# A change to a kernel

A Trainium2 kernel in Tile. Each change is traced through the code before it is run; then its result is given, and at the end why.

## The inputs

From the reference program:

~~~python
D_MODEL = 1024
BATCH = 1
SEQ = 2048
DEPTH = 1
DEC_BATCH = 8
DEC_SEQ = 8
PAST_LEN = 16384
PAGE_SIZE = 128
D_PLE = 256
CONF_WIDTH = D_MODEL // 2
CONF_K = 31
DN_HEADS = 4
DN_HEAD_DIM = 128
DN_WIDTH = DN_HEADS * DN_HEAD_DIM
DN_CONV_K = 4
MIX_WIDTH = CONF_WIDTH + DN_WIDTH
IN_COLS = 2 * CONF_WIDTH + 4 * DN_WIDTH + 2 * DN_HEADS
D_FF = 2816
FFN_CONV_K = 3
CHUNK = 64
EPS = 1e-6
kernel_name = 'hybrid_conformer_gdn_step'
_drawn_inputs = setup_inputs
def setup_inputs(seed: int = 0) -> dict:
    key = jax.random.key(seed)
    ks = jax.random.split(key, 32)
    nrm = lambda k, shape, s=1.0: jax.random.normal(k, shape, jnp.float32) * s
    gain = lambda k, shape: 1.0 + 0.02 * jax.random.normal(k, shape, jnp.float32)
    dt = jnp.exp(jax.random.uniform(ks[20], (DEPTH, DN_HEADS), jnp.float32, np.log(1e-3), np.log(1e-1)))
    return {
        'x_prompt': nrm(ks[0], (BATCH, SEQ, D_MODEL)),
        'x_sample': nrm(ks[1], (DEC_BATCH, DEC_SEQ, D_MODEL)),
        'p_prompt': nrm(ks[2], (DEPTH, BATCH, SEQ, D_PLE)),
        'p_sample': nrm(ks[3], (DEPTH, DEC_BATCH, DEC_SEQ, D_PLE)),
        'state_conf_buf': nrm(ks[4], (DEPTH, DEC_BATCH, CONF_K - 1, CONF_WIDTH), 0.5),
        'state_dn_conv_buf': nrm(ks[5], (DEPTH, DEC_BATCH, DN_CONV_K - 1, 3 * DN_WIDTH)),
        'state_dn_S': nrm(ks[6], (DEPTH, DEC_BATCH, DN_HEADS, DN_HEAD_DIM, DN_HEAD_DIM)),
        'state_ffn_buf': nrm(ks[7], (DEPTH, DEC_BATCH, FFN_CONV_K - 1, 2 * D_FF)),
        'norm_mix_g': gain(ks[8], (DEPTH, D_MODEL)),
        'w_in': nrm(ks[9], (DEPTH, D_MODEL, IN_COLS), D_MODEL ** -0.5),
        'conf_dw_w': nrm(ks[10], (DEPTH, CONF_K, CONF_WIDTH), CONF_K ** -0.5),
        'conf_dw_b': nrm(ks[11], (DEPTH, CONF_WIDTH), 0.01),
        'conf_ln_g': gain(ks[12], (DEPTH, CONF_WIDTH)),
        'conf_ln_b': nrm(ks[13], (DEPTH, CONF_WIDTH), 0.02),
        'dn_conv_w': nrm(ks[14], (DEPTH, DN_CONV_K, 3 * DN_WIDTH), DN_CONV_K ** -0.5),
        'dn_a_log': jnp.log(jax.random.uniform(ks[15], (DEPTH, DN_HEADS), jnp.float32, 1.0, 16.0)),
        'dn_dt_bias': dt + jnp.log(-jnp.expm1(-dt)),
        'dn_norm_g': gain(ks[16], (DEPTH, DN_HEAD_DIM)),
        'w_out': nrm(ks[17], (DEPTH, MIX_WIDTH, D_MODEL), MIX_WIDTH ** -0.5),
        'norm_ffn_g': gain(ks[18], (DEPTH, D_MODEL)),
        'w_up': nrm(ks[19], (DEPTH, D_MODEL, 2 * D_FF), D_MODEL ** -0.5),
        'ffn_conv_w': nrm(ks[21], (DEPTH, FFN_CONV_K, 2 * D_FF), FFN_CONV_K ** -0.5),
        'ffn_conv_b': nrm(ks[22], (DEPTH, 2 * D_FF), 0.01),
        'w_down': nrm(ks[23], (DEPTH, D_FF, D_MODEL), D_FF ** -0.5),
        'w_ple': nrm(ks[24], (DEPTH, D_PLE, D_MODEL), D_PLE ** -0.5),
        'w_ple_gate': nrm(ks[25], (DEPTH, D_MODEL, D_MODEL), D_MODEL ** -0.5),
        'norm_final_g': gain(ks[26], (D_MODEL,)),
    }
def setup_inputs(seed=0):
    import zlib
    import numpy as np
    out = dict(_drawn_inputs(seed))
    spreads = {}
    factors = {'conf_dw_b': 7.29,
     'conf_ln_g': 6.374,
     'conf_ln_b': 7.336,
     'dn_norm_g': 7.175,
     'norm_ffn_g': 2.908,
     'ffn_conv_b': 8.0,
     'norm_final_g': 2.788}
    for name, (base, spread) in spreads.items():
        noise = np.random.default_rng([zlib.crc32(name.encode()), seed]).standard_normal(out[name].shape)
        drawn = base * np.exp(spread * noise) if base else spread * noise
        out[name] = __import__('jax').numpy.asarray(drawn.astype(out[name].dtype))
    for name, factor in factors.items():
        out[name] = (out[name] * factor).astype(out[name].dtype)
    return out
~~~

## The kernel

This version passes the check below. Parts that the changes do not touch are left out, as marked.

~~~python
from contextlib import ExitStack
import concourse.bass as bass
import concourse.tile as tile
from concourse import mybir
from concourse.masks import make_identity
from concourse._compat import with_exitstack
F32 = mybir.dt.float32
F32R = mybir.dt.float32r
I32 = mybir.dt.int32
AF = mybir.ActivationFunctionType
ALU = mybir.AluOpType
PSUM = bass.MemoryType.PSUM
DRAM = bass.MemoryType.DRAM
P = 128
D = 1024
KD = D // P
SEQ = 2048
NSQ = 8
LSQ = 8
NSAM = NSQ * LSQ
H = 4
CW = 512
FT = 22
# ... lines 24 to 26 left out
NTS = (2, 3, 3, 3, 3, 2)
NPASS = len(NTS)
NTM = max(NTS)
NMAX = max(n * P + (NSAM if i == NPASS - 1 else 0) for i, n in enumerate(NTS))
RSQ = 20
# ... lines 32 to 39 stand in the diff
    ctx: ExitStack,
    tc: tile.TileContext,
    x_prompt, x_sample, p_prompt, p_sample, st_conf, st_dn, st_S, st_ffn,
    norm_mix_g, w_in, conf_dw_w, conf_dw_b, conf_ln_g, conf_ln_b, dn_conv_w, dn_a_log, dn_dt_bias,
    dn_norm_g, w_out, norm_ffn_g, w_up, ffn_conv_w, ffn_conv_b, w_down, w_ple, w_ple_gate, norm_final_g,
    y_prompt, y_sample, o_conf_p, o_dn_p, o_S_p, o_ffn_p, o_conf_s, o_dn_s, o_S_s, o_ffn_s,
):
    nc = tc.nc
    V, A, G, T, SY = nc.vector, nc.scalar, nc.gpsimd, nc.tensor, nc.sync
    cpool = ctx.enter_context(tc.tile_pool(name="cpool", bufs=1))
    big = ctx.enter_context(tc.tile_pool(name="big", bufs=1))
    wp = ctx.enter_context(tc.tile_pool(name="wp", bufs=2))
    rp = ctx.enter_context(tc.tile_pool(name="rp", bufs=2))
    dp = ctx.enter_context(tc.tile_pool(name="dp", bufs=2))
    pg = ctx.enter_context(tc.tile_pool(name="pg", bufs=3, space=PSUM))
    pm = ctx.enter_context(tc.tile_pool(name="pm", bufs=2, space=PSUM))
    pd = ctx.enter_context(tc.tile_pool(name="pd", bufs=3, space=PSUM))
    dr = ctx.enter_context(tc.tile_pool(name="dr", bufs=2, space=DRAM))
    hw = ctx.enter_context(tc.tile_pool(name="hw", bufs=1, space=DRAM))
    uid = [0]
    def nm(s):
        uid[0] += 1
        return f"{s}_{uid[0]}"
    def const(shape, dt=F32, name="c"):
        return cpool.tile(shape, dt, tag=name, name=name)
    def bank():
        return pm.tile([P, 512], F32, tag="m", name=nm("m"))
    def dbank():
        return pd.tile([P, 512], F32, tag="d", name=nm("d"))
    def gbank():
        return pg.tile([P, 512], F32, tag="g", name=nm("g"))
    def bc(ap, n, axis):
        s = list(ap.shape)
        s.insert(axis, n)
        return ap.unsqueeze(axis).to_broadcast(s)
    def mm(out, lhsT, rhs, start, stop, skip=True):
        T.matmul(out, lhsT=lhsT, rhs=rhs, start=start, stop=stop, skip_group_check=skip)
    def trn(out, in_):
# ... lines 78 to 84 stand in the diff
        else:
            e.tensor_scalar(out=out, in0=in0, scalar1=s1, scalar2=s2, op0=op0, op1=op1)
    def tt(e, out, a, b, op):
        e.tensor_tensor(out=out, in0=a, in1=b, op=op)
    def act(out, in_, f=AF.Copy, **kw):
        A.activation(out, in_, f, **kw)
    MUL, ADD, SUB, MAX = ALU.mult, ALU.add, ALU.subtract, ALU.max
    ident = const([P, P], name="ident")
# ... lines 93 to 110 left out
    one1 = const([P, P], name="one1")
    V.memset(one1, 1.0)
    def xio(name, shape=(P, D)):
        return wp.tile(list(shape), F32, tag="xio", name=nm(name), bufs=3)
    def raw_tile(name, shape=(P, KD, P)):
        return wp.tile(list(shape), F32, tag="xio", name=nm(name), bufs=3)
    def t_tile(name="t"):
        return rp.tile([P, NMAX], F32, tag="t", name=nm(name), bufs=3)
    def r_tile(tag, w=NMAX, dt=F32):
        return rp.tile([P, w], dt, tag=tag, name=nm(tag), bufs=3)
    def srow_tile():
        return rp.tile([P, NSQ, 38], F32, tag="srow", name=nm("srow"), bufs=2)
    def h_tile(name="h"):
        return rp.tile([P, 512], F32, tag="h", name=nm(name), bufs=2)
    def pair(tag, bufs, dt=F32):
        return dp.tile([P, 2, P], dt, tag=tag, name=nm(tag), bufs=bufs)
    def load_T(name, rows, ncol, dst=None):
        R = sum(r.shape[0] for r in rows)
        nb = ncol // P
# ... lines 130 to 132 left out
        for c0 in range(0, ncol, D):
# ... lines 134 to 148 left out
    W = {}
# ... lines 150 to 167 left out
    cfh = const([P, 4, 30 + NSAM], name="cfh")
# ... lines 169 to 174 left out
    def staged(items, stages, stagger=1):
        st = [dict() for _ in items]
        out = []
        for tick in range((len(items) - 1) * stagger + len(stages)):
            for i, it in enumerate(items):
                k = tick - i * stagger
                if 0 <= k < len(stages):
                    out.append((tick, lambda f=stages[k], a=st[i], it=it: f(a, *it)))
        return out
    def run(thunks):
        for _, f in thunks:
            f()
    def split(src, hi, lo, hi_e="a", lo_e="g"):
        if hi_e == "a":
            act(hi, src)
# ... lines 190 to 196 stand in the diff
        w = w_tile()
        if key in halves:
            SY.dma_start(w.bitcast(F32), halves[key])
        else:
# ... lines 201 to 210 stand in the diff
        return ready.pop(0)
    def cols(w, c):
        return w.rearrange("(k p) c -> p k c", p=P)[:, :, c:c + P]
    def load_w(name, *at):
        key = (name, *at)
        if name == "ba":
            return ba_weights()
        if name == "down":
            nk = min(FG, FT - at[0])
            w = KD // nk * P
            rows = w_down[0, at[0] * P:(at[0] + nk) * P, :].rearrange("(k p) c -> p k c", p=P)
            return wblock(key, rows[:, :, at[1] * w:(at[1] + 1) * w], nk=nk)
        w = dict(w_in=w_in, w_out=w_out, w_up=w_up, w_gate=w_ple_gate)[name][0]
        return wblock(key, cols(w, at[0]), lo_e="v" if name in ("w_in", "w_out") and at[0] // P % 2 else "g")
    def gemm(ps, w, m, nk):
        whi, wlo = w
        mhi, mlo = m
        for k in range(nk):
# ... lines 229 to 237 stand in the diff
            k *= d
        t = dp.tile([P, RSQ if tag == "r" else 4], F32, tag=tag + "t", name=nm("rt"), bufs=2)[:p, :k]
        xh = dp.tile([P, RSQ if tag == "r" else 4], F32, tag=tag + "x", name=nm("rx"), bufs=2)[:p, :k]
        if len(x.shape) == 3:
            t, xh = (a.rearrange("p (i j) -> p i j", j=x.shape[2]) for a in (t, xh))
        ts(V, t.bitcast(I32), x.bitcast(I32), 1, ALU.arith_shift_right)
        ts(V, y.bitcast(I32), t.bitcast(I32), -1.0, MUL, float(0x5F3759DF), ADD)
        ts(V, xh, x, -0.5, MUL)
        for _ in range(3):
# ... lines 247 to 256 left out
    def token_rs(acc, q):
        ps = bank()
        for i, (t, c0, L) in enumerate(q.tiles):
            mm(ps[:L, t:t + 1], acc[:, c0:c0 + L], one1[:, 0:1], i == 0, i == len(q.tiles) - 1)
        v = dp.tile([P, 8], F32, tag="var", name=nm("var"), bufs=2)
        rs = dp.tile([P, 8], F32, tag="rsv", name=nm("rsv"), bufs=2)
# ... lines 263 to 274 left out
        for off, q0, ln in seg(q):
# ... lines 276 to 286 left out
    def make_pass(ip):
        q = Pass()
        q.ip = ip
        q.t0 = sum(NTS[:ip]) * P
        q.nt = NTS[ip]
        q.np = q.nt * P
        q.sam = ip == NPASS - 1
        q.n = q.np + (NSAM if q.sam else 0)
        q.tiles = [(t, t * P, P) for t in range(q.nt)] + ([(q.nt, q.np, NSAM)] if q.sam else [])
        return q
    def load_x(q, c0, L):
        xt = xio("xt")
        SY.dma_start(xt[:L], x_prompt[0, q.t0 + c0:q.t0 + c0 + L, :] if L == P else
# ... lines 300 to 308 stand in the diff
            for half in range(2):
                act(dbank()[:L], s["xt"][:L, half * 512:half * 512 + 512], AF.Square, accum_out=sx[:L, half:half + 1])
            v, rs = (dp.tile([P, 1], F32, tag="sy", name=nm("sy"), bufs=2) for _ in range(2))
            tt(V, v[:L], sx[:L, 0:1], sx[:L, 1:2], ADD)
            ts(V, v[:L], v[:L], 1.0 / D, MUL, EPS, ADD)
            rsqrt(rs[:L], v[:L])
            s["dg"] = dg = dp.tile([P, P], F32, tag="dg", name=nm("dg"), bufs=2)
            ts(V, dg[:L, :L], ident[:L, :L], rs[:L, 0:1], MUL)
        def turn(s, t, c0, L):
            xt = s["xt"]
            for half in range(2):
# ... lines 320 to 322 left out
                act(xt[:, half * 4 * L:(half + 1) * 4 * L], ps[:, :4 * L])
            SY.dma_start(q.xT[:, :, c0:c0 + L], xt[:, 0:KD * L].rearrange("p (b l) -> p b l", l=L))
        def bcast(s, t, c0, L):
            dg = s["dg"]
            ps = dbank()
            mm(ps[:, 0:L], one1[:L, :], dg[:L, :L], True, True)
            s["rb"] = dg[:, 0:L]
# ... lines 330 to 369 stand in the diff
                z.QKs = smb[:, 0:256].rearrange("p (h i) -> p h i", h=H)
                z.Ts = smb[:, 256:512].rearrange("p (h i) -> p h i", h=H)
            z.ssk, z.ssq, z.rk, z.irk = sm("ssk"), sm("ssq"), sm("rk"), sm("irk")
            G.memset(z.ssk, 1.0)
# ... lines 374 to 380 stand in the diff
            G.tensor_copy(row[:, 0:3], dnh[:, j, 0:3])
            if sam:
                G.tensor_copy(srow[:, :, 0:3], dnS[:, j, 4:28].rearrange("p (s r) -> p s r", r=3))
            ps = gbank()
            gemm_w(ps[:, :n], w, q.hT, 0, n)
            to_row(q, row, srow, 3, ps, lambda o, i, *a: act(o, i))
# ... lines 387 to 398 left out
        def dn_tail(j):
            if j < 8:
                y = z.qk[:, 4 + j if j < 4 else j - 4, :]
                ss = z.ssq if j < 4 else z.ssk
                ps = bank()
                sq = t_tile("sq")
                act(sq[:, :n], y[:, :n], AF.Square)
                for t, c0, L in tiles:
                    mm(ps[:L, t:t + 1], sq[:, c0:c0 + L], one1[:, 0:1], t == 0, t == len(tiles) - 1)
                V.tensor_copy(ss[:, 0:nt, j % 4], ps[:, 0:nt])
                if sam:
                    V.tensor_copy(ss[:NSAM, nt:nt + 1, j % 4], ps[:NSAM, nt:nt + 1])
            else:
                h, y = j - 8, z.y
                ps = bank()
                for t in range(nt):
                    trn(ps[:, t * P:(t + 1) * P], y[:, t * P:(t + 1) * P])
                tt(V, z.vtk[:, 0:nt, h * P:(h + 1) * P], ps[:, :nt * P].rearrange("p (t c) -> p t c", c=P),
                   bc(z.irk[:, 0:nt, h], P, 2), MUL)
                if sam:
                    ps = bank()
# ... lines 420 to 426 stand in the diff
            act(th[:, :n], ps[:, :n], AF.Tanh, scale=0.5)
# ... lines 428 to 437 stand in the diff
                for g in range(2):
                    SY.dma_start(st[:120, g], st_conf[0, 4 * g:4 * g + 4, :, b * P:(b + 1) * P].rearrange(
# ... lines 440 to 450 stand in the diff
            act(th[:, :n], pt[:, :n], AF.Tanh, scale=0.5)
            def put(o, i, off, ln):
                a = th[:, off:off + ln]
                stt(V, o, sv(a) if len(o.shape) == 3 else a, 1.0, i, ADD, MUL)
            to_row(q, row, srow, 30, z.pv, put)
            G.tensor_copy(cfh[:, b, 0:30], row[:, np_:np_ + 30])
            if sam:
                G.tensor_copy(sv(cfh[:, b, 30:30 + NSAM]), srow[:, :, 30:38])
        def conf_sam(b, t0):
            cfS, row, srow = W["cf"], z.rows[:, b, :], sr[b]
            ys = sv(row[:, 30 + np_:30 + n])
            win = raw_tile("win", (P, 4, NSQ, 31))
            for t in range(4):
                tt(V, win[:, t], srow[:, :, t0 + t:t0 + t + 31], bc(cfS[:, b, 0:31], NSQ, 1), MUL)
            V.tensor_reduce(out=ys[:, :, t0:t0 + 4].rearrange("p s t -> p t s"), in_=win,
                            axis=mybir.AxisListType.X, op=ADD)
            if t0:
                ts(V, row[:, 30 + np_:30 + n], row[:, 30 + np_:30 + n], cfS[:, b, 31:32], ADD)
        accs = {}
        def conv(b, t0, t1):
            cfS, row = W["cf"], z.rows[:, b, :]
            if t0 == 0:
                accs[b] = rp.tile([P, NMAX], F32, tag="cacc", name=nm("cacc"), bufs=1)[:, 0:np_]
            acc, o = accs[b], row[:, 30:30 + np_]
            for tap in range(t0, t1):
                w = cfS[:, b, tap:tap + 1]
                i, d = row[:, tap:tap + np_], o if tap == 30 else acc
                if tap == 0:
                    act(d, i, AF.Identity, scale=w, bias=cfS[:, b, 31:32])
# ... lines 480 to 491 stand in the diff
            G.memset(bt, 0.0)
            for t, c0, L in tiles:
                trn(ps[:L, t * 16:(t + 1) * 16], basb[:, c0:c0 + L])
# ... lines 495 to 502 stand in the diff
            xx = sm("xx")
            tt(V, xx, ba[:, :, 4:8], bc(W["dtb"], NG, 1), ADD)
            yy = sm("yy")
            ts(V, yy, xx, -1.0, MUL)
            tt(V, yy, yy, xx, MAX)
            act(yy, yy, AF.Exp, scale=-1.0)
            z.xx, z.yy = xx, yy
        def soft():
            xx, yy = z.xx, z.yy
            s1 = sm("s1")
            ts(V, s1, yy, 2.0, ADD)
            V.reciprocal(s1, s1)
# ... lines 515 to 530 stand in the diff
            grhs = flat(gg[:, 0:nt, :])
# ... lines 532 to 538 stand in the diff
                tt(V, gsel, bc(seqm, H, 2), bc(gg[:NSAM, nt, :], NSQ, 1), MUL)
                ps = bank()
                gs = gg[:NSAM, nt, :]
                mm(ps[:NSAM, 0:4], Us, gs, True, False)
                mm(ps[:NSAM, 4:8], Ls, gs, False, True)
                z.egs = dp.tile([NSAM, 2, H], F32, tag="egs", name=nm("egs"), bufs=1)
# ... lines 545 to 550 left out
        def k_norm(h0):
            def u(a):
                return a[:, :, h0:h0 + 2]
            ssk, rk, be, nb, irk, eg = z.ssk, z.rk, z.be, z.nb, z.irk, z.eg
            ts(V, u(ssk), u(ssk), EPS, ADD)
            rsqrt(u(rk), u(ssk))
            tt(V, u(be), u(be), u(rk), MUL)
            stt(V, u(nb), u(be), -1.0, u(rk), MUL, MUL)
            ts(V, u(be)[:, 0:nt], u(be)[:, 0:nt], -1.0, MUL)
            tt(V, u(irk), u(ssk), u(rk), MUL)
            tt(V, u(eg[:, 1]), u(eg[:, 1]), u(rk)[:, 0:nt], MUL)
            if sam:
                tt(V, z.egs[:, 1, h0:h0 + 2], z.egs[:, 1, h0:h0 + 2], rk[:NSAM, nt, h0:h0 + 2], MUL)
# ... lines 564 to 583 left out
        def gram_q(s, t, c0, L, h0, um, lm, nm_o, qk_o):
# ... lines 585 to 590 left out
        def q_decay(s, t, c0, L, h0, um, lm, nm_o, qk_o):
            pv = dbank()[:, 0:2 * P].rearrange("p (h i) -> p h i", h=2)
# ... lines 593 to 596 left out
            tt(V, qd, qd, de[:, :, :L], MUL)
        units = [[(t, c0, L, h0, Um, Lm, lambda t=t: NM(t), lambda t=t: QK(t)) for t, c0, L in tiles[:nt]]
                 for h0 in (0, 2)]
        def inv_begin():
            scr = dr.tile([4, NH, B, B], F32, tag="scr", name=nm("scr"))
            for b in range(4):
# ... lines 603 to 609 stand in the diff
            for hf in range(2):
                SY.dma_start(z.Ab[hf * 64:hf * 64 + 4 * NH], scr.rearrange("b q j i -> (b q) j i"))
            z.Tb = Tb = zf[:, B * B:B * B + B * 16].rearrange("p (i c) -> p i c", c=16)
            G.memset(Tb, 0.0)
            for hf in range(2):
                G.affine_select(out=Tb[hf * 64:(hf + 1) * 64], in_=Tb[hf * 64:(hf + 1) * 64],
                                compare_op=ALU.not_equal, fill=1.0, base=-16 * hf, pattern=[[1, B], [-1, 16]],
                                channel_multiplier=0)
        def inv_step(j):
            w = min(j + 1, 16)
            m = B - 1 - j
            tv = t_tile("tv")[:, 0:m * w].rearrange("p (i c) -> p i c", c=w)
            tt(V, tv, bc(z.Ab[:, j, j + 1:B], w, 2), bc(z.Tb[:, j, 0:w], m, 1), MUL)
            tt(V, z.Tb[:, j + 1:B, 0:w], z.Tb[:, j + 1:B, 0:w], tv, ADD)
        def inv_end():
# ... lines 625 to 629 left out
        def q_norm():
# ... lines 631 to 674 left out
        def inv_b(s, t, c0, hp, full=False):
# ... lines 676 to 726 left out
        sums, last = {}, {}
# ... lines 728 to 831 left out
        def ln_a(s, tl):
# ... lines 833 to 835 left out
            for i, (t, c0, _) in enumerate(tl):
# ... lines 837 to 839 left out
                st = dp.tile([P, 6], F32, tag="st", name=nm("st"), bufs=2)
# ... lines 841 to 849 left out
        def ln_b(s, tl):
# ... lines 851 to 855 left out
        def swish(b):
            cfS, y = W["cf"], q.cc[:, b, 0:n]
            th = t_tile()
            act(th[:, :n], y, AF.Tanh, scale=cfS[:, b, 32:33], bias=cfS[:, b, 33:34])
            act(y, y, AF.Identity, scale=cfS[:, b, 32:33], bias=cfS[:, b, 33:34])
            stt(V, y, th[:, :n], 1.0, y, ADD, MUL)
# ... lines 862 to 927 stand in the diff
                q.mx = big.tile([P, 2, KD, NMAX], F32R, tag="H1", name=nm("mx"))
            src = q.cc[:, b, 0:q.n] if b < 4 else q.zs[:, b - 4, 0:q.n]
            split(src, q.mx[:, 0, b, 0:q.n], q.mx[:, 1, b, 0:q.n], "a", "g" if b % 3 == 0 else "v")
        return [((), lambda b=b: part(b)) for b in range(KD)]
    def units_w(q):
        n = q.n
        def proj(ob):
            if ob == 0:
                q.X = big.tile([P, KD, NMAX], F32, tag="X", name=nm("X"), bufs=2)
                SY.dma_start(q.X[:, :, 0:n], q.xT)
# ... lines 938 to 944 stand in the diff
        return [((("w_out", ob * P),), lambda ob=ob: proj(ob)) for ob in range(KD)]
    def units_norm(q):
        n = q.n
# ... lines 948 to 964 stand in the diff
        z = {}
        def begin():
            z["f"] = big.tile([P, 2 * FG * 2 * NMAX], F32R, tag="F", name=nm("fbuf"))
            if sam:
                z["st"] = big.tile([P, 2 * FT, 2 * NSQ], F32, tag="zs", name=nm("fst"))
                load_T("fst", [st_ffn[0].rearrange("s r c -> (s r) c")], 2 * DFF, z["st"])
        def half(col):
            ffS = W["ff"]
            w = get()
            y = r_tile("y")
            row = r_tile("row", NMAX + 3)
            srow = srow_tile() if sam else None
            G.tensor_copy(row[:, 0:2], ffh[:, col, 0:2])
# ... lines 978 to 984 stand in the diff
            if sam:
                G.tensor_copy(ffh[:, col, 2:18].rearrange("p (s r) -> p s r", r=2), srow[:, :, 8:10])
            for tap in (1, 0):
                for o, i in taps(q, y, row, srow, tap):
                    stt(V, o, i, ffS[:, col, tap:tap + 1], o, MUL, ADD)
# ... lines 990 to 996 left out
        def val(f, slot, j):
            y = half(FT + f)
            tt(V, y[:, :n], y[:, :n], z["g"][:, :n], MUL)
            split(y[:, :n], ff_ap(slot, 0, j, 0, n), ff_ap(slot, 1, j, 0, n))
        def down(nk, slot, i):
# ... lines 1002 to 1008 stand in the diff
                tt(V, xs, xs, ps[:, :n], ADD)
        out.append(((), begin))
        pend = []
        for g0 in range(0, FT, FG):
            slot = (g0 // FG) % 2
            nk = min(FG, FT - g0)
# ... lines 1015 to 1021 left out
    def units_x2(q):
        def part(b):
            if b == 0:
                q.x2 = big.tile([P, 2, KD, NMAX], F32R, tag="H2", name=nm("x2"))
            split(q.X[:, b, 0:q.n], q.x2[:, 0, b, 0:q.n], q.x2[:, 1, b, 0:q.n], "a", "v" if b % 2 else "g")
        def pT():
            q.pT = big.tile([P, 2, 2, NMAX], F32R, tag="zs", name=nm("pT"))
# ... lines 1029 to 1038 left out
    def units_l(q):
        n = q.n
        def ple(ob):
            if ob == 0:
                q.acc2 = rp.tile([P, NMAX], F32, tag="acc", name=nm("acc"), bufs=1)
            praw = r_tile("row", NMAX + 3)[:, 0:2 * P].rearrange("p (k c) -> p k c", c=P)
            SY.dma_start(praw, cols(w_ple[0], ob * P))
            ph, pl = (r_tile("y", NMAX, F32R)[:, 0:2 * P].rearrange("p (k c) -> p k c", c=P) for _ in range(2))
            split(praw, ph, pl)
            w = get()
            pp = bank()
# ... lines 1050 to 1056 stand in the diff
            xs = q.X[:, ob, 0:n]
            stt(V, xs, th[:, :n], 0.5, xs, MUL, ADD)
            add_sq(q.acc2[:, :n], xs, ob == 0)
            ts(V, xs, xs, gains[:, ob, 2:3], MUL)
# ... lines 1061 to 1073 left out
    def store_T(src, R, nb, outs):
        for b0 in range(0, nb, 8):
            k = min(8, nb - b0)
            st = xio("so")
# ... lines 1078 to 1088 left out
        st = xio("so", (P, CW))
        ps = bank()
# ... lines 1091 to 1099 left out
    def ba_weights():
        w = w_tile()
        bah = w[:, 0]
# ... lines 1103 to 1110 left out
        halves["ba"] = hw.tile([P, KD, P], F32, tag="halves_ba", name="halves_ba")
        SY.dma_start(halves["ba"], bah.bitcast(F32))
        return bah, None
    def merge(front, back):
        out, k = [], 0
        for i, u in enumerate(front):
            out.append(u)
            while k < len(back) and back[k][0] * len(front) <= i + 1:
                out.append(back[k][1:])
                k += 1
        return out + [u[1:] for u in back[k:]]
    ps_ = [make_pass(ip) for ip in range(NPASS)]
    def small():
        load_small()
        for name, src in (("dtb", dn_dt_bias), ("nea", dn_a_log)):
            W[name] = load_bcast(name, src)
        act(W["nea"], W["nea"], AF.Exp)
# ... lines 1128 to 1136 stand in the diff
        w = units_w(q)
# ... lines 1138 to 1152 stand in the diff
            plan += merge(units_f(q), back)
    for keys, _ in plan:
        stream.extend(keys)
    for _, f in plan:
# ... lines 1157 to 1163 left out
def kernel(**inputs):
# ... lines 1165 to 1171 left out
    for name in _INS:
        a = _np.ascontiguousarray(inputs[name])
        arrays[f"in_{name}_dram"] = a
        args.append(nc.dram_tensor(f"in_{name}_dram", a.shape, _mybir.dt.from_np(a.dtype), kind="ExternalInput").ap())
    for i, shape in enumerate(_OUTS):
        args.append(nc.dram_tensor(f"out_{i}_dram", shape, _mybir.dt.float32, kind="ExternalOutput").ap())
# ... lines 1178 to 1181 left out
~~~

## The check

Each version is built for the chip and then run in the instruction-level simulator with its race detector on. The run must end, and the outputs must be finite and agree with the reference within bounds. A version can fail by a data race, a semaphore race, a deadlock, NaN or inf, wrong values, a read of memory that it has not written, or a refusal by the build. The simulator fills memory that was never written with NaN and refuses most reads of bytes that still belong to an earlier tile. Tile gives a tile its slot at its first write; tiles of one tag take their slots in the order in which the code first writes them, while other ready work may be reordered; a deadlock over slots is found when the kernel is built. The race detector takes semaphore waits and drains, with what follows from them, as order. Queue order serves between TensorE's matmuls and transposes, except in the row-tile case below; on another engine it does not order a compute instruction's write after an earlier compute instruction's read, whatever the distance. It also counts as data races, when nothing orders them, two engines on one PSUM bank and 32-partition quadrant, reads included; two matmuls from different row tiles of one tiling mode into one bank and quadrant; and two Pool instructions in which different Q7 cores both read or both write the same 16 partitions, the cores being counted from each operand's start partition. A wait on an engine's compute instruction covers its earlier compute instructions. Most reads of SBUF or PSUM bytes last written under another tensor's name are refused, padding included.

## Change 1, to the kernel above

~~~diff
--- before.py
+++ after.py
@@ -32,8 +32,7 @@
 OFF = 9
 ZB = 3
 STAG = (1, 1)
-SAM0 = 0
-SAMD = 1
+LIVE = ("ssk", "ssq", "rk", "irk", "be", "gg", "nb", "xx", "yy")
 B = 32
 @with_exitstack
 def step_kernel(
@@ -78,7 +77,7 @@
         k = in_.shape[0]
         T.transpose(out, in_, ident[:k, :k])
     def stt(e, out, in0, scalar, in1, op0, op1):
-        e.scalar_tensor_tensor(out=out, in0=in0, scalar=scalar, in1=in1, op0=op0, op1=op1)
+        return e.scalar_tensor_tensor(out=out, in0=in0, scalar=scalar, in1=in1, op0=op0, op1=op1)
     def ts(e, out, in0, s1, op0, s2=None, op1=None):
         if op1 is None:
             e.tensor_scalar(out=out, in0=in0, scalar1=s1, scalar2=None, op0=op0)
@@ -190,7 +189,7 @@
         else:
             V.tensor_copy(hi, src)
         tt(G if lo_e == "g" else V, lo, src, hi.bitcast(F32), SUB)
-    halves = {}
+    halves, seen = {}, set()
     def w_tile():
         return wp.tile([P, 2, KD, P], F32R, tag="w", name=nm("w"), bufs=3)
     def wblock(key, src, hi_e="a", lo_e="g", nk=KD):
@@ -201,10 +200,14 @@
             raw = raw_tile("raw")
             SY.dma_start(raw if nk == KD else raw.rearrange("p (k o) c -> p k (o c)", k=nk), src)
             split(raw, w[:, 0], w[:, 1], hi_e, lo_e)
+            if key[0] in ("w_up", "down") and key not in seen and (key[1] // P + key[-1]) % 2:
+                seen.add(key)
+                return w[:, 0], w[:, 1]
             halves[key] = hw.tile([P, 2, KD, P], F32, tag=nm("halves"), name=nm("halves"))
             SY.dma_start(halves[key], w.bitcast(F32))
         return w[:, 0], w[:, 1]
-    stream, ready = [], []
+    stream, ready, hold = [], [], {}
+    alone = {("w_in", c + b * P) for c in (0, CW) for b in (3, 0)}
     def get():
         while len(ready) < 3 and stream:
             ready.append(load_w(*stream.pop(0)))
@@ -229,9 +232,11 @@
             mm(ps, whi(k), mhi(k), k == 0, False, skip=False)
             mm(ps, whi(k), mlo(k), False, False, skip=False)
             mm(ps, wlo(k), mhi(k), False, k == nk - 1, skip=False)
+    def halfs(a):
+        return a[:, 0], a[:, 1]
     def gemm_w(ps, w, hT, c0, cw):
         gemm(ps, (lambda k: w[0][:, k, :], lambda k: w[1][:, k, :]),
-             (lambda k: hT[:, 0, k, c0:c0 + cw], lambda k: hT[:, 1, k, c0:c0 + cw]), KD)
+             (lambda k: hT[0][:, k, c0:c0 + cw], lambda k: hT[1][:, k, c0:c0 + cw]), KD)
     def rsqrt(y, x, tag="r"):
         p, k = x.shape[0], 1
         for d in x.shape[1:]:
@@ -300,9 +305,9 @@
                      x_sample.rearrange("s t d -> (s t) d"))
         return xt
     def units_a(q):
-        q.xT = dr.tile([P, KD, q.n], F32, tag="xT", name=nm("xT"), bufs=2)
-        st = [dict() for _ in q.tiles]
         def fetch(s, t, c0, L):
+            if t == 0:
+                q.xT = dr.tile([P, KD, q.n], F32, tag="xT", name=nm("xT"), bufs=2)
             s["xt"] = load_x(q, c0, L)
         def stats(s, t, c0, L):
             sx = dp.tile([P, 2], F32, tag="sq1", name=nm("sx"), bufs=2)
@@ -330,40 +335,66 @@
             act(s["rb"], ps[:, 0:L])
         def scale(s, t, c0, L):
             if t == 0:
-                q.hT = big.tile([P, 2, KD, NMAX], F32R, tag="H1", name=nm("hT"))
+                if q.ip == 0:
+                    q.hT = halfs(big.tile([P, 2, KD, q.n], F32R, tag="H1", name=nm("hT")))
+                elif q.ip == 1:
+                    q.hT = [big.tile([P, KD, NMAX], F32R, tag="X", name=nm("hT"), bufs=2) for _ in range(2)]
+                else:
+                    q.hT = halfs(big.tile([P, 2, KD, NMAX], F32R, tag="H1", name=nm("hT")))
             for half in range(2):
                 bs = slice(half * 4, half * 4 + 4)
                 hv = h_tile()[:, :4 * L].rearrange("p (j l) -> p j l", j=4)
                 for j in range(4):
                     k = half * 4 + j
                     stt(V, hv[:, j], s["xt"][:, k * L:(k + 1) * L], gains[:, k, 0:1], s["rb"], MUL, MUL)
-                split(hv, q.hT[:, 0, bs, c0:c0 + L], q.hT[:, 1, bs, c0:c0 + L], "a", "v" if half else "g")
+                split(hv, q.hT[0][:, bs, c0:c0 + L], q.hT[1][:, bs, c0:c0 + L], "a", "v" if half else "g")
         return [((), f) for _, f in staged([a for a in q.tiles], [fetch, stats, turn, bcast, scale], 2)]
-    def units_b(q, g0, g1):
+    def units_b(q, pl):
         tiles, sam, n, np_, nt = q.tiles, q.sam, q.n, q.np, q.nt
         NG = NTM + 1
         NH = nt * H
-        RW = NMAX + 30
+        first, second = q.ip == 0, q.ip == 1
+        NX = n if first else NMAX
+        RW = NX + 30
         out = []
+        def take(key):
+            if second and key in hold:
+                return hold.pop(key)
+            w = get()
+            if first and key not in alone:
+                hold[key] = w
+            return w
         def add(place, f, *keys):
             out.append((place, keys, f))
         class St:
             pass
         z = St()
         def sm(tag, last=H):
-            return dp.tile([P, NG, last], F32, tag=tag, name=nm(tag), bufs=1)
+            return dp.tile([P, NG, last], F32, tag=tag, name=nm(tag), bufs=2 if tag in LIVE else 1)
         def flat(ap):
             return ap.rearrange("p t h -> p (t h)")
         def begin():
-            H2 = big.tile([P, 8 * NMAX + NTM * 512 + 4 * RW], F32, tag="H2", name=nm("H2"))
-            o1, o2 = 8 * NMAX, 8 * NMAX + NTM * 512
-            z.qk = H2[:, 0:o1].rearrange("p (b n) -> p b n", n=NMAX)
+            o1 = 8 * NX
+            o2 = o1 + (nt if first else NTM) * 512
+            o3 = o2 + 4 * RW
+            if first:
+                H2 = big.tile([P, 2 * KD * NMAX], F32, tag="hT2", name=nm("H2"))
+                o4 = o3 + nt * H * B
+                z.Tc = H2[:, o3:o4].rearrange("p (q i) -> p q i", i=B)
+                z.zs = H2[:, o4:o4 + H * NX].rearrange("p (h n) -> p h n", n=NX)
+                z.zf = H2[:, o4:]
+                z.DT = big.tile([P, 2, nt, H, P], F32, tag="F", name=nm("DT"))
+            else:
+                H2 = big.tile([P, 8 * NMAX + NTM * 512 + 4 * RW], F32, tag="H2", name=nm("H2"))
+                z.DT = big.tile([P, 2, NTM, H, P], F32, tag="DT", name=nm("DT"))
+                z.Tc = big.tile([P, NTM * H, B], F32, tag="Tc", name=nm("Tc"))
+                z.zs = big.tile([P, H, NMAX], F32, tag="zs", name=nm("zs"))
+                z.zf = z.zs.rearrange("p h n -> p (h n)")
+            q.zs = z.zs
+            z.qk = H2[:, 0:o1].rearrange("p (b n) -> p b n", n=NX)
             z.vtk = H2[:, o1:o2].rearrange("p (t c) -> p t c", c=512)
-            z.rows = H2[:, o2:o2 + 4 * RW].rearrange("p (b n) -> p b n", n=RW)
+            z.rows = H2[:, o2:o3].rearrange("p (b n) -> p b n", n=RW)
             q.cc = z.rows[:, :, 30:RW]
-            z.DT = big.tile([P, 2, NTM, H, P], F32, tag="DT", name=nm("DT"))
-            z.Tc = big.tile([P, NTM * H, B], F32, tag="Tc", name=nm("Tc"))
-            q.zs = z.zs = big.tile([P, H, NMAX], F32, tag="zs", name=nm("zs"))
             if sam:
                 z.vts = h_tile("vts")[:NSAM]
                 smb = h_tile("smb")[:NSAM]
@@ -374,7 +405,7 @@
             G.memset(z.ssq, 1.0)
         def dn_block(j):
             dnS, qk = W["dn"], z.qk
-            w = get()
+            w = take(("w_in", D + j * P))
             row = r_tile("row", NMAX + 3)
             y = qk[:, 4 + j if j < 4 else j - 4, :] if j < 8 else r_tile("y")
             srow = srow_tile() if sam else None
@@ -420,7 +451,7 @@
                     trn(ps[:NSAM, :P], y[:, np_:n])
                     ts(V, z.vts[:, h * P:(h + 1) * P], ps[:NSAM, :P], z.irk[:NSAM, nt, h:h + 1], MUL)
         def z_block(h):
-            w = get()
+            w = take(("w_in", 2560 + h * P))
             ps = gbank()
             gemm_w(ps[:, :n], w, q.hT, 0, n)
             th = t_tile()
@@ -428,10 +459,8 @@
             stt(V, z.zs[:, h, 0:n], th[:, :n], 1.0, ps[:, :n], ADD, MUL)
         sr = {}
         def conf_val(b):
-            wv = get()
-            row = z.rows[:, b, :]
+            wv = take(("w_in", b * P))
             srow = sr[b] = srow_tile() if sam else None
-            G.tensor_copy(row[:, 0:30], cfh[:, b, 0:30])
             if sam:
                 ps = bank()
                 st = raw_tile("cst", (P, 2, P))
@@ -440,11 +469,12 @@
                         "s r c -> (s r) c"))
                     trn(ps[:, g * 120:(g + 1) * 120], st[:120, g])
                 ts(V, srow[:, :, 0:30], ps[:, 0:240].rearrange("p (s r) -> p s r", r=30), 2.0, MUL)
-            z.pv = gbank()
+            z.pv = dbank() if second and ("w_in", b * P) not in alone else gbank()
             gemm_w(z.pv[:, :n], wv, q.hT, 0, n)
         def conf_gate(b):
             row, srow = z.rows[:, b, :], sr[b]
-            wg = get()
+            G.tensor_copy(row[:, 0:30], cfh[:, b, 0:30])
+            wg = take(("w_in", CW + b * P))
             pt = gbank()
             gemm_w(pt[:, :n], wg, q.hT, 0, n)
             th = t_tile()
@@ -480,12 +510,12 @@
                 else:
                     stt(V, d, i, w, acc, MUL, ADD)
         def ba():
-            bah = get()[0]
+            bah = take(("ba",))[0]
             basb = r_tile("y")[:16]
             ps = gbank()
             for k in range(KD):
-                mm(ps[:, :n], bah[:, k, :], q.hT[:, 0, k, 0:n], k == 0, False, skip=False)
-                mm(ps[:, :n], bah[:, k, :], q.hT[:, 1, k, 0:n], False, k == KD - 1, skip=False)
+                mm(ps[:, :n], bah[:, k, :], q.hT[0][:, k, 0:n], k == 0, False, skip=False)
+                mm(ps[:, :n], bah[:, k, :], q.hT[1][:, k, 0:n], False, k == KD - 1, skip=False)
             act(basb[:, :n], ps[:16, :n])
             ps = bank()
             bt = dp.tile([P, NG, 16], F32, tag="bt", name=nm("bt"), bufs=1)
@@ -495,8 +525,8 @@
             V.tensor_copy(bt[:, 0:nt, :], ps[:, :nt * 16].rearrange("p (t c) -> p t c", c=16))
             if sam:
                 V.tensor_copy(bt[:NSAM, nt, :], ps[:NSAM, nt * 16:(nt + 1) * 16])
-            ba = sm("ba", 8)
-            tt(V, ba, bt[:, :, 0:8], bt[:, :, 8:16], ADD)
+            ba = bt[:, :, 0:8]
+            tt(V, ba, ba, bt[:, :, 8:16], ADD)
             z.be = be = sm("be")
             act(be, ba[:, :, 0:4], AF.Tanh, scale=0.5)
             ts(V, be, be, 0.5, MUL, 0.5, ADD)
@@ -515,16 +545,16 @@
             tt(V, s1, s1, yy, MUL)
             s2 = sm("s2")
             tt(V, s2, s1, s1, MUL)
-            pl = sm("pl")
-            ts(V, pl, s2, 2.0 / 15, MUL, 2.0 / 13, ADD)
+            po = sm("pl")
+            ts(V, po, s2, 2.0 / 15, MUL, 2.0 / 13, ADD)
             for d in (11, 9, 7, 5, 3, 1):
-                tt(V, pl, pl, s2, MUL)
-                ts(V, pl, pl, 2.0 / d, ADD)
-            tt(V, pl, pl, s1, MUL)
+                tt(V, po, po, s2, MUL)
+                ts(V, po, po, 2.0 / d, ADD)
+            tt(V, po, po, s1, MUL)
             ts(V, xx, xx, 0.0, MAX)
-            tt(V, pl, pl, xx, ADD)
+            tt(V, po, po, xx, ADD)
             z.gg = sm("gg")
-            tt(V, z.gg, pl, bc(W["nea"], NG, 1), MUL)
+            tt(V, z.gg, po, bc(W["nea"], NG, 1), MUL)
         def eg_unit():
             gg = z.gg
             ps = bank()
@@ -532,7 +562,7 @@
             mm(ps[:, 0:NH], Um, grhs, True, False)
             mm(ps[:, NH:2 * NH], Lm, grhs, False, False)
             mm(ps[:, 2 * NH:3 * NH], one1, grhs, False, True)
-            z.eg = dp.tile([P, 3, nt, H], F32, tag="eg", name=nm("eg"), bufs=1)
+            z.eg = dp.tile([P, 3, nt, H], F32, tag="eg", name=nm("eg"), bufs=2)
             act(z.eg.rearrange("p a t h -> p (a t h)"), ps[:, 0:3 * NH], AF.Exp)
             if sam:
                 gsel = dp.tile([NSAM, NSQ, H], F32, tag="gsel", name=nm("gsel"), bufs=1)
@@ -603,7 +633,7 @@
                 SY.dma_start(scr[b].rearrange("q j i -> j q i"),
                              z.DT[b * B:(b + 1) * B, 0, 0:nt].rearrange("p t h i -> p (t h) i")[
                                  :, :, b * B:(b + 1) * B])
-            zf = z.zs.rearrange("p h n -> p (h n)")
+            zf = big.tile([P, B * B + B * 16], F32, tag="H1", name=nm("zf")) if second else z.zf
             z.Ab = zf[:, 0:B * B].rearrange("p (j i) -> p j i", i=B)
             if 4 * NH < 64:
                 G.memset(z.Ab, 0.0)
@@ -862,66 +892,112 @@
         def spread(thunks, p0, p1):
             for i, f in enumerate(thunks):
                 add(p0 + (p1 - p0) * i / max(len(thunks), 1), f[1] if isinstance(f, tuple) else f)
-        seq = [("cv", 3), ("cg", 3), ("dn", 4), ("cv", 0), ("cg", 0), ("dn", 5), ("dn", 6), ("cv", 1), ("cg", 1),
-               ("dn", 7), ("cv", 2), ("cg", 2)] + [("dn", j) for j in (0, 1, 2, 3, 8, 9, 10, 11)] + [
-                   ("z", h) for h in range(H)]
-        dg = (g1 - g0) / len(seq)
-        at = {}
-        add(g0 - 0.02, begin)
-        add(g0 - 0.019, ba, ("ba",))
-        add(g0 + 0.01, soft)
-        add(g0 + 0.03, eg_unit)
-        for i, (what, j) in enumerate(seq):
-            p = g0 + dg * i
-            at[what, j] = p
+        def keys(*key):
+            return () if second and key not in alone else (key,)
+        add(pl.begin, begin)
+        add(pl.at["ba", 0], ba, *keys("ba"))
+        add(pl.soft, soft)
+        add(pl.eg, eg_unit)
+        for (what, j), p in pl.at.items():
             if what == "cv":
-                add(p, lambda j=j: conf_val(j), ("w_in", j * P))
+                add(p, lambda j=j: conf_val(j), *keys("w_in", j * P))
             elif what == "cg":
-                add(p, lambda j=j: conf_gate(j), ("w_in", CW + j * P))
+                add(p, lambda j=j: conf_gate(j), *keys("w_in", CW + j * P))
             elif what == "dn":
-                add(p, lambda j=j: dn_block(j), ("w_in", D + j * P))
-                add(p + 0.9 * dg, lambda j=j: dn_tail(j))
-            else:
-                add(p, lambda j=j: z_block(j), ("w_in", 2560 + j * P))
-        spread(staged(units[0] + units[1], [decay]), g0 + 0.05, at["dn", 5])
-        for i, j in enumerate((5, 7)):
-            add(at["dn", j] + 1.3 * dg, lambda i=i: k_norm(2 * i))
-            spread(staged(units[i], [gram_k]), at["dn", j] + 1.6 * dg, at["dn", j] + 2.6 * dg)
-        pi = at["dn", 7] + 2.7 * dg
-        add(pi, inv_begin)
-        steps = [lambda j=j: inv_step(j) for j in range(B - 1)]
-        spread(steps, pi + 0.03, pi + 0.15)
-        add(pi + 0.151, inv_end)
-        for i, j in enumerate((1, 3)):
-            spread(staged(units[i], [gram_q]), at["dn", j] + 1.6 * dg, at["dn", j] + 2.6 * dg)
-        add(at["dn", 3] + 2.7 * dg, q_norm)
-        p = at["cg", 3] + dg
-        cw = (0.86 - p) / 4
-        for b in (3, 0, 1, 2):
-            p = max(p, at["cg", b] + dg)
-            e = p + cw
-            spread([lambda b=b, t=t: conv(b, t, min(t + 2, 31)) for t in range(0, 31, 2)], p, e)
+                add(p, lambda j=j: dn_block(j), *keys("w_in", D + j * P))
+                add(p + pl.tail, lambda j=j: dn_tail(j))
+            elif what == "z":
+                add(p, lambda j=j: z_block(j), *keys("w_in", 2560 + j * P))
+        spread(staged(units[0] + units[1], [decay]), *pl.decay)
+        for i in range(2):
+            add(pl.k_norm[i], lambda i=i: k_norm(2 * i))
+            spread(staged(units[i], [gram_k]), *pl.gram_k[i])
+            spread(staged(units[i], [gram_q]), *pl.gram_q[i])
+        add(pl.inv[0], inv_begin)
+        spread([lambda j=j: inv_step(j) for j in range(B - 1)], pl.inv[1], pl.inv[2])
+        add(pl.inv[2] + 0.001, inv_end)
+        add(pl.q_norm, q_norm)
+        for b, p0, p1 in pl.conv:
+            spread([lambda b=b, t=t: conv(b, t, min(t + 2, 31)) for t in range(0, 31, 2)], p0, p1)
             if sam:
-                spread([lambda b=b, t=t: conf_sam(b, t) for t in (0, 4)], p, p + 0.05)
-            p = e
+                spread([lambda b=b, t=t: conf_sam(b, t) for t in (0, 4)], p0, p0 + 0.05)
         todo = [(t, c0, hp) for t, c0, L in tiles[:nt] for hp in range(2)]
         it_i = staged(todo, [inv_a, inv_b, inv_c, inv_d, inv_f], STAG[0])
         it_s = [(k + OFF, f) for k, f in staged(todo, [resid, v_new, state, out_a, out_b], STAG[1])]
         it = it_i + it_s
-        i0 = max(g1 + 0.01, pi + 0.19)
         if sam:
-            p = at["dn", 3] + 2.8 * dg
+            p = pl.smp
             spread([smp_begin] + staged(smp_tiles, [decay, gram_k, gram_q, q_decay]) + [smp_out], p, p + 0.10)
             add(p + 0.14, smp_inv)
             it += [(k + 8, f) for k, f in staged([(h,) for h in range(H)],
                                                  [smp_a, smp_b, smp_c, smp_d, smp_e, smp_f, smp_g], 3)]
         it.sort(key=lambda x: x[0])
-        spread(it, i0, 0.965)
+        spread(it, *pl.scan)
         items = [(tiles[0:2],)] + ([(tiles[2:nt],)] if nt > 2 else []) + ([(tiles[nt:],)] if sam else [])
-        spread(staged(items, [ln_a, ln_b]), 0.87, 0.92)
-        spread([lambda b=b: swish(b) for b in range(4)], 0.925, 0.96)
+        spread(staged(items, [ln_a, ln_b]), *pl.ln)
+        spread([lambda b=b: swish(b) for b in range(4)], *pl.swish)
         out.sort(key=lambda u: u[0])
         return out
+    class Places:
+        pass
+    def usual_places(g0, g1):
+        pl = Places()
+        seq = [("cv", 3), ("cg", 3), ("dn", 4), ("cv", 0), ("cg", 0), ("dn", 5), ("dn", 6), ("cv", 1), ("cg", 1),
+               ("dn", 7), ("cv", 2), ("cg", 2)] + [("dn", j) for j in (0, 1, 2, 3, 8, 9, 10, 11)] + [
+                   ("z", h) for h in range(H)]
+        dg = (g1 - g0) / len(seq)
+        pl.begin = g0 - 0.02
+        pl.at = {("ba", 0): g0 - 0.019}
+        pl.at.update({k: g0 + dg * i for i, k in enumerate(seq)})
+        dn = [pl.at["dn", j] for j in range(12)]
+        pl.tail = 0.9 * dg
+        pl.soft, pl.eg = g0 + 0.01, g0 + 0.03
+        pl.decay = (g0 + 0.05, dn[5])
+        pl.k_norm = [dn[j] + 1.3 * dg for j in (5, 7)]
+        pl.gram_k = [(dn[j] + 1.6 * dg, dn[j] + 2.6 * dg) for j in (5, 7)]
+        pl.gram_q = [(dn[j] + 1.6 * dg, dn[j] + 2.6 * dg) for j in (1, 3)]
+        pi = dn[7] + 2.7 * dg
+        pl.inv = (pi, pi + 0.03, pi + 0.15)
+        pl.q_norm = dn[3] + 2.7 * dg
+        p = pl.at["cg", 3] + dg
+        cuts = [p + (0.86 - p) * x for x in (0, 0.2, 0.42, 0.70, 1.0)]
+        pl.conv = [(b, max(cuts[i], pl.at["cg", b] + dg), cuts[i + 1]) for i, b in enumerate((3, 0, 1, 2))]
+        pl.smp = dn[3] + 2.8 * dg
+        pl.scan = (max(g1 + 0.01, pi + 0.19), 0.965)
+        pl.ln, pl.swish = (0.87, 0.92), (0.925, 0.96)
+        return pl
+    def joint_places(second):
+        pl = Places()
+        seq = [("ba", 0)] + [("dn", j) for j in (4, 5, 6, 7)] + [("cv", 1), ("cg", 1)] + [
+            ("dn", j) for j in (8, 9, 10, 11)] + [("cv", 2), ("cg", 2)] + [("dn", j) for j in (0, 1, 2, 3)] + [
+                ("z", h) for h in range(H)]
+        own = [("cv", 3), ("cg", 3), ("cv", 0), ("cg", 0)]
+        lag = 0.4 if second else 0.0
+        pl.at = {k: 4 + i + lag for i, k in enumerate(seq)}
+        pl.at.update(zip(own, (25, 26, 50, 51) if second else (0, 1, 2, 3)))
+        pl.begin = 3.8 if second else -0.5
+        pl.tail = 0.9
+        pl.soft, pl.eg = 5.5 + lag / 2, 6.0 + lag / 2
+        pl.k_norm = [7.3 + lag, 9.2 + lag]
+        if second:
+            pl.decay = (100.0, 100.07)
+            pl.gram_k = [(100.03, 100.09), (100.09, 100.14)]
+            pl.gram_q = [(100.16, 100.22), (100.22, 100.28)]
+            pl.inv = (100.145, 100.18, 100.32)
+            pl.q_norm = 100.3
+            pl.conv = [(b, 100.01 + 0.2 * i, 100.21 + 0.2 * i) for i, b in enumerate((1, 2, 3, 0))]
+            pl.scan = (100.36, 100.965)
+            pl.ln, pl.swish = (100.85, 100.91), (100.915, 100.95)
+        else:
+            pl.decay = (6.3, 8.5)
+            pl.gram_k = [(7.6, 8.6), (9.5, 10.5)]
+            pl.inv = (10.7, 11.7, 16.5)
+            pl.gram_q = [(19.6, 20.6), (21.6, 22.6)]
+            pl.q_norm = 22.7
+            pl.conv = [(3, 2.0, 7.0), (0, 7.0, 12.0), (1, 12.0, 17.0), (2, 17.0, 22.0)]
+            pl.scan = (17.6, 27.5)
+            pl.ln, pl.swish = (22.3, 25.0), (25.0, 26.5)
+        return pl
     def units_mx(q):
         def part(b):
             if b == 0:
@@ -938,7 +1014,7 @@
                 q.acc = rp.tile([P, NMAX], F32, tag="acc", name=nm("acc"), bufs=1)
             w = get()
             ps = gbank()
-            gemm_w(ps[:, :n], w, q.mx, 0, n)
+            gemm_w(ps[:, :n], w, halfs(q.mx), 0, n)
             xs = q.X[:, ob, 0:n]
             tt(V, xs, xs, ps[:, :n], ADD)
             add_sq(q.acc[:, :n], xs, ob == 0)
@@ -948,17 +1024,19 @@
         def stats():
             q.hT2 = big.tile([P, 2, KD, NMAX], F32R, tag="hT2", name=nm("hT2"))
             rs = token_rs(q.acc, q)
-            ps = bank()
+            q.dgs = []
+            for t, c0, L in q.tiles:
+                q.dgs.append(dp.tile([P, P], F32, tag="Zt", name=nm("dg"), bufs=ZB))
+                ts(V, q.dgs[-1][:L, :L], ident[:L, :L], rs[:L, t:t + 1], MUL)
+        def spread_rs():
+            q.nps = ps = bank()
             for i, (t, c0, L) in enumerate(q.tiles):
-                dg = dp.tile([P, P], F32, tag="Zt", name=nm("dg"), bufs=ZB)
-                ts(V, dg[:L, :L], ident[:L, :L], rs[:L, t:t + 1], MUL)
-                mm(ps[:, c0:c0 + L], one1[:L, :], dg[:L, :L], i == 0, i == len(q.tiles) - 1)
-            q.nps = ps
+                mm(ps[:, c0:c0 + L], one1[:L, :], q.dgs[i][:L, :L], i == 0, i == len(q.tiles) - 1)
         def part(b):
             h = h_tile()
             stt(V, h[:, :n], q.X[:, b, 0:n], gains[:, b, 1:2], q.nps[:, :n], MUL, MUL)
             split(h[:, :n], q.hT2[:, 0, b, 0:n], q.hT2[:, 1, b, 0:n], "a", "v" if b % 2 else "g")
-        return [((), stats)] + [((), lambda b=b: part(b)) for b in range(KD)]
+        return [((), stats), ((), spread_rs)] + [((), lambda b=b: part(b)) for b in range(KD)]
     def units_f(q):
         n, np_, sam = q.n, q.np, q.sam
         out = []
@@ -978,7 +1056,7 @@
             if sam:
                 G.tensor_copy(srow[:, :, 0:2], z["st"][:, col, :].rearrange("p (s r) -> p s r", r=2))
             ps = gbank()
-            gemm_w(ps[:, :n], w, q.hT2, 0, n)
+            gemm_w(ps[:, :n], w, halfs(q.hT2), 0, n)
             to_row(q, row, srow, 2, ps, lambda o, i, *a: act(o, i))
             act(y[:, :n], ps[:, :n], AF.Identity, scale=ffS[:, col, 2:3], bias=ffS[:, col, 3:4])
             G.tensor_copy(ffh[:, col, 0:2], row[:, np_:np_ + 2])
@@ -1002,7 +1080,7 @@
             w = get()
             m = KD // nk
             for o in range(m):
-                ps = gbank()
+                ps = bank() if q.ip == 0 and o % 2 else gbank()
                 gemm(ps[:, :n], (lambda k: w[0][:, k * m + o, :], lambda k: w[1][:, k * m + o, :]),
                      (lambda k: ff_ap(slot, 0, k, 0, n), lambda k: ff_ap(slot, 1, k, 0, n)), nk)
                 xs = q.X[:, i * m + o, 0:n]
@@ -1050,7 +1128,7 @@
             gemm(pp[:, :n], (lambda k: ph[:, k, :], lambda k: pl[:, k, :]),
                  (lambda k: q.pT[:, 0, k, 0:n], lambda k: q.pT[:, 1, k, 0:n]), 2)
             ps = gbank()
-            gemm_w(ps[:, :n], w, q.x2, 0, n)
+            gemm_w(ps[:, :n], w, halfs(q.x2), 0, n)
             th = t_tile()
             act(th[:, :n], ps[:, :n], AF.Tanh, scale=0.5)
             stt(V, th[:, :n], th[:, :n], 1.0, pp[:, :n], ADD, MUL)
@@ -1128,9 +1206,12 @@
         ts(V, W["nea"], W["nea"], -1.0, MUL)
     def even(units, p0, p1):
         return [(p0 + (p1 - p0) * i / len(units), *u) for i, u in enumerate(units)]
-    first = ps_[0]
-    plan = units_a(first) + [((), small)]
-    plan += [u[1:] for u in units_b(first, 0.10, 0.62)] + [((), load_ffn)] + units_mx(first)
+    u0, u1 = units_b(ps_[0], joint_places(False)), units_b(ps_[1], joint_places(True))
+    joint = u0 + [u for u in u1 if u[0] < 49] + even(units_a(ps_[1]), 0.1, 3.8) + [(1.6, (), small)]
+    um = units_mx(ps_[0])
+    joint += even(um[0:4], 26.6, 27.4) + even(um[4:8], 27.6, 28.4) + [(22.8, (), load_ffn)]
+    joint.sort(key=lambda u: u[0])
+    plan = units_a(ps_[0]) + [u[1:] for u in joint]
     for ip, q in enumerate(ps_):
         prev = ps_[ip - 1] if ip else None
         nxt = None if q.sam else ps_[ip + 1]
@@ -1138,15 +1219,19 @@
         if prev is not None:
             x2 = units_x2(prev)
             w = [u for i in range(KD) for u in (w[i], x2[i])] + x2[KD:]
-        plan += w + units_norm(q)
-        ua = units_a(nxt) if nxt is not None else []
+        nr = units_norm(q)
         if prev is not None:
-            plan += merge(units_l(prev), even(ua, 0.0, 0.75))
+            ua = units_a(nxt) if nxt is not None else []
+            lu = units_l(prev)
+            plan += w + [nr[0], lu[0], nr[1], lu[1]] + nr[2:] + merge(lu[2:], even(ua, 0.0, 0.75))
+        else:
+            own = [u[1:] for u in u1 if 49 < u[0] < 100]
+            plan += w + [nr[0], own[0], nr[1]] + own[1:] + nr[2:]
         if q.sam:
             plan += [((), store_mix)] + units_f(q) + [((), store_ffn)] + units_x2(q) + units_l(q)
         else:
-            back = even(ua, 0.01, 0.20) if prev is None else []
-            back += units_b(nxt, *((0.23, 0.66) if prev is None else (0.04, 0.55)))
+            back = [(u[0] - 100, *u[1:]) for u in u1 if u[0] >= 100] if prev is None else units_b(
+                nxt, usual_places(0.04, 0.55))
             um = units_mx(nxt)
             back += even(um[0:4], 0.962, 0.975) + even(um[4:8], 0.985, 1.0)
             back.sort(key=lambda u: u[0])
~~~

### Trace

1. The hunks in order.
 - Constants: `SAM0` and `SAMD` go, `LIVE` comes. `stt` returns its instruction.
 - `halves, seen`: some `w_up` and `down` blocks skip the DRAM copy of their split on first use. `hold` and `alone` are added.
 - `halfs` and `gemm_w` take hT as a pair of [P, KD, n] views.
 - `units_a`: `xT` is made in `fetch`. hT of pass 0 is tag H1 with width `q.n`; hT of pass 1 is two tiles of tag X; later passes use H1.
 - `units_b`: `take`, LIVE tags with bufs=2, a pass-0 layout in tag hT2, and DT of pass 0 in tag F.
 - The `cfh` copy moves from `conf_val` to `conf_gate`, and `z.pv` of pass 1 may be a d bank. `ba` works in `bt`; `pl` becomes `po`; `eg` has bufs=2; `zf` of pass 1 is tag H1.
 - Placement moves into `usual_places` and `joint_places`.
 - `units_norm` splits into `stats` and `spread_rs`. `down` may use an m bank. The plan joins passes 0 and 1.

2. Skipped `halves`. A `w_up` key is (name, column), so `key[1] // P + key[-1]` can be odd. The first use returns the split without a DRAM copy. On the second use `key in halves` is false, so the block is loaded and split again. The `seen` set then lets it store. Both paths give the same bytes.

3. Pass-0 layout in the hT2 tile, 2*KD*NMAX = 2*8*384 = 6144 elements (NMAX is the larger of 384 and 256+64). With NX = 256 and nt = 2: o1 = 2048, o2 = 3072, RW = 286, o3 = 3072 + 1144 = 4216, o4 = 4216 + 256 = 4472. zs ends at 4472 + 1024 = 5496. zf has 6144 - 4472 = 1672 elements, and it needs 32*32 + 32*16 = 1536. It fits.
 zf lies over zs. The inverse runs from 10.7 to about 16.5, while the first `z_block` stands at 20 (seq index 16, plus 4) and writes through `z.zs`, a view of the same tile. Tile's tracking of that tile orders the write.

4. Are the shared weights in order? Pass 0 takes ("ba",) at 4 and sets `hold`; pass 1 pops it at 4.4. The next `get()` comes at 5. Tag w has 3 slots and `ready` holds up to 3. A fourth w tile needs the release of one of the three, and the first one's last reader is at 4.4, already earlier in the code. The last shared pair, z 3, stands at 23 and 23.4. No key is left in `hold`. The keys in `alone` (blocks 3 and 0) are streamed separately for pass 1, at 25, 26, 50 and 51.

5. New PSUM use. Pass 1's `z.pv` for block 1 is a d bank from 9.4 until the gate at 10.4. Pass 0's `gram_k` for h0=2 is spread over two thunks, at 9.5 and 10.0. Their bank counts are in left-out lines. The gate needs a g bank and a t tile, not a gram result in the printed code. This remains unproved either way from the print.

6. Moved names. `small` at 1.6 fills W before conv at 2.0 and before `ba` at 4. The `cfh` copy in `conf_gate` precedes `to_row` there, and pass 0's gate for each block (1, 3, 10, 16) precedes pass 1's (26, 51, 10.4, 16.4), so the carry is in order. `ba = bt[:, :, 0:8]` is an in-place add on identical bytes, with the second input disjoint.
 Pass 1's zf in H1 comes after mx of pass 0, whose readers are `proj`. Those are earlier in the code than place 100.145.

7. Tag X. Who holds its two slots? Pass 1's `scale` at t == 0 runs
 `q.hT = [big.tile([P, KD, NMAX], F32R, tag="X", name=nm("hT"), bufs=2) for _ in range(2)]`,
 so the hi half and the lo half take both slots before place 3.8. Their readers include all of pass 1's `gemm_w(..., q.hT, ...)`, up to the last ones, in `conf_val(0)` at 50 and `conf_gate(0)` at 51.
 The third tile of tag X is pass 0's residual, in `proj` at ob == 0:
 `q.X = big.tile([P, KD, NMAX], F32, tag="X", name=nm("X"), bufs=2)` followed by `SY.dma_start(q.X[:, :, 0:n], q.xT)`.
 That DMA is its first write, so it needs a slot released by hT hi or hT lo.

8. Where do the readers at 50 and 51 stand in the plan? `joint` takes only `u[0] < 49`. For ip == 0 the code has `own = [u[1:] for u in u1 if 49 < u[0] < 100]` and then `plan += w + [nr[0], own[0], nr[1]] + own[1:] + nr[2:]`. Here `own` is [cv 0, cg 0]. All eight `proj` units and `stats` therefore come first in the code, and both hT tiles are still to be read.

9. Could the scheduler move cv 0 and cg 0 ahead of the X load, since ready work may be reordered? Their own tiles decide.
 - g banks: `gbank()` has bufs=3. Each `proj(ob)` takes one, and its release needs `tt(V, xs, xs, ps[:, :n], ADD)`, which reads `q.X`. Without X, proj 0, 1 and 2 fill all three banks and none is released. Proj 3's bank cannot be placed. `conf_val(0)` takes its `z.pv` as `gbank()`, because ("w_in", 0) is in `alone`. That is the ninth g tile counted from proj 0, and tiles of one tag are first written in code order.
 - w tiles: the keys for cv 0 and cg 0 stand after the eight w_out keys in `stream`. Tag w has 3 slots, and the tiles of proj 3 onward are released only after their gemms, which lack a bank.

10. The cycle: X of pass 0 waits for the release of an hT half. That waits for the gemms of cv 0 and cg 0. These wait for g banks behind proj 3 to 7. Those wait for `tt` of proj 0, which waits for X. Could X use a slot freed by only one half? Each gate gemm reads hi and lo alike, in `mm(ps, whi(k), mlo(k), ...)` and `mm(ps, whi(k), mhi(k), ...)`, so neither half is released earlier. The cycle does not depend on timing.

11. Remaining places. `spread_rs` reads `q.dgs` from tag Zt with bufs ZB = 3, and a pass has at most 3 entries (2 + 1 in the last), so they fit. The new `bank()` in `down` stays in PSUM and is written by TensorE only. The growth in dp is nine LIVE tags of 4*4*4 = 64 bytes and an `eg` copy of at most 144 bytes, padded to 160, with 128 bytes of `ba` removed. The total for SBUF cannot be formed from the print.

12. Weighing. The layout, weight sharing and carried state hold up, and the d-bank question is only possible trouble. The X cycle is certain on every schedule and is met while slots are assigned, before any data runs. The forecast is a deadlock found at build time on tag X: pass 1's two hT halves hold it while pass 0's residual must enter before their last readers.

Verdict before the run: it deadlocks (chance of passing: 4 in 100).

### Result

The version deadlocked.

~~~text
DeadlockException: Deadlock detected!
Tile var_1436_8239 (needed by I-8241, InstMemset from kernel.py::268) is waiting for a slot of tag 'var' of pool 'dp' (bufs=2); all of that tag's slots are held by var_1293_7590, var_608_3598.
Tile X_563_3315 (needed by I-3316, InstDMACopy from kernel.py::1013) is waiting for a slot of tag 'X' of pool 'big' (bufs=2); all of that tag's slots are held by hT_80_417, hT_81_418.
Tile bt_2359_13819 (needed by I-13820, InstMemset from kernel.py::522) is waiting for a slot of tag 'bt' of pool 'dp' (bufs=1); all of that tag's slots are held by bt_1463_8354.
Tile ssk_3148_19091 (needed by I-19095, InstMemset from kernel.py::404) is waiting for a slot of tag 'ssk' of pool 'dp' (bufs=2); all of that tag's slots are held by ssk_1455_8326, ssk_2351_13791.
Tile row_672_3909 (needed by I-3910, InstTensorCopy from kernel.py::1055) is waiting for a slot of tag 'row' of pool 'rp' (bufs=3); all of that tag's slots are held by row_643_3746, row_650_3793, row_660_3849.
Tile zf_709_4184 (needed by I-4185, InstMemset from kernel.py::639) is waiting for a slot of tag 'H1' of pool 'big' (bufs=1); all of that tag's slots are held by mx_560_3286.
Tile ssq_2352_13792 (needed by I-13796, InstMemset from kernel.py::405) is waiting for a slot of tag 'ssq' of pool 'dp' (bufs=2); all of that tag's slots are held by ssq_126_659, ssq_1456_8327.
Tile g_586_3431 (needed by I-3432, InstMatmult from kernel.py::75) is waiting for a slot of tag 'g' of pool 'pg' (bufs=3); all of that tag's slots are held by g_569_3325, g_574_3359, g_580_3395.
Tile raw_621_3657 (needed by I-3658, InstDMACopy from kernel.py::201) is waiting for a slot of tag 'xio' of pool 'wp' (bufs=3); all of that tag's slots are held by raw_589_3461, raw_595_3497, raw_615_3621.
Tile w_588_3460 (needed by I-3463, InstActivation from kernel.py::89) is waiting for a slot of tag 'w' of pool 'wp' (bufs=3); all of that tag's slots are held by w_570_3352, w_576_3388, w_582_3424.
[cut]
~~~

## Trying a fix

Steps 7 to 10 found this: hT_80 and hT_81 hold tag X's two slots, so X_563 waits and g_586 stays behind it. One hT half must leave X; tag DT has equal size and is free until place 100. The message is cut.

~~~diff
--- before.py
+++ after.py
@@ -339,5 +339,6 @@
                     q.hT = halfs(big.tile([P, 2, KD, q.n], F32R, tag="H1", name=nm("hT")))
                 elif q.ip == 1:
-                    q.hT = [big.tile([P, KD, NMAX], F32R, tag="X", name=nm("hT"), bufs=2) for _ in range(2)]
+                    q.hT = [big.tile([P, KD, NMAX], F32R, tag="X", name=nm("hT"), bufs=2),
+                            big.tile([P, KD, NMAX], F32R, tag="DT", name=nm("hT"))]
                 else:
                     q.hT = halfs(big.tile([P, 2, KD, NMAX], F32R, tag="H1", name=nm("hT")))
~~~

The hi half keeps one X slot and pass 0's residual takes the other. The lo half needs 8*384 = 3072 elements, exactly DT's 2*3*4*128, so no space is added. Pass 0's DT lives in F, and pass 1's DT is likely first written by `decay` at 100.0, after the last hT reader at 51. A hidden race or a d-bank fault remains possible, but the slot cycle is gone. Chance of passing: 88 in 100.

The patched version passed the check.

The run confirms that the patch cures the slot cycle in the check; the patched version was not run on a chip. "One hT half must leave X" is too strong: by the printed code, placing the block 0 units before `proj(0)` would also end that wait. That `decay` writes DT first rests on left-out lines. The patch gives up one freedom: pass 1's DT waits for the low half's last reader. No printed line needs a like mend.

## Why change 1 failed

As the check states, a tile takes its slot at its first write. A slot comes free only after the last use of the tile that holds it. Where every slot of a tag is held, a first write placed ahead of the holders' last readers therefore closes a cycle once those readers wait for the work that it holds up.

Before the change, hT was one tile of tag H1. Tag X served the residuals `q.X`, so hT could not keep pass 0's residual out.

On a chip. The build stops while the instructions are being ordered, so no program exists and nothing reaches a chip.

The trace in hindsight. Steps 7 to 10 decided it.

Step 3 is false in "the first `z_block` stands at 20 (seq index 16, plus 4)". The list has ("ba", 0), four dn, cv, cg, four dn, cv, cg and four dn before it, which is 17 entries, so its index is 17 and its place 21. Step 4 is false in "The last shared pair, z 3, stands at 23 and 23.4". Index 20 gives 24 and 24.4. Neither changes the finding.

Step 5 left the d-bank question open, resting on left-out lines. The patched version keeps that `dbank()` line and passed, so the line brings no failure in this check.

To carry over. When a change gives a tile a slot of a tag that a later tile also needs, check that a slot is left for the later tile's first write. If all are held, the last uses of at least one holder must stand before that write in the plan, or must not wait, through slots or data, for the work that it holds up.
